# A change to a kernel

A Trainium2 kernel in Tile. Each change is traced through the code before it is run; then its result is given, and at the end why.

## The inputs

From the reference program:

~~~python
D_MODEL = 1024
BATCH = 1
SEQ = 256
DEPTH = 2
N_META = 16
BLOCK_Q = 128
ROPE_THETA = 10000.0
RMS_EPS = 1e-6
DA_HEADS = 8
DA_HEAD_DIM = 64
DSA_HEADS = 16
DSA_HEAD_DIM = 64
IDX_HEADS = 8
IDX_DIM = 64
TOPK_MAX = 256
DSA_QKV = DSA_HEADS * DSA_HEAD_DIM
DSA_SPLITS = [DSA_QKV, 2 * DSA_QKV, 3 * DSA_QKV,
              3 * DSA_QKV + IDX_HEADS * IDX_DIM,
              3 * DSA_QKV + IDX_HEADS * IDX_DIM + IDX_DIM]
DSA_IN_WIDTH = DSA_SPLITS[-1] + IDX_HEADS
ROPE_DIM = 64
BIG_SCORE = 1e30
FFN_HIDDEN = 2816
CONV_WIDTH = 3
N_EVEN = (DEPTH + 1) // 2
N_ODD = DEPTH // 2
D_PLE = 256
D_FF = 2816
EPS = 1e-6
N_NORMS = 5
NEG_BIG = -1e30
F_MIN = 1e-6
LB_MAX = 0.999
A_HEADS = 8
A_HEAD_DIM = 64
A_WIDTH = A_HEADS * A_HEAD_DIM
A_CHUNK = 128
B_HEADS = 4
B_KEY_DIM = 128
B_VAL_DIM = 128
B_KW = B_HEADS * B_KEY_DIM
B_VW = B_HEADS * B_VAL_DIM
B_CHUNK = 64
EVEN_IN = 2 * A_WIDTH + 2 * B_KW + 2 * B_VW
EVEN_OUT = A_WIDTH + B_VW
C_HEADS = 8
C_NOPE = 128
C_ROPE = 64
C_V = 128
def setup_inputs(seed=0):
    out = dict(first_inputs(seed))
    for name, value in second_inputs(seed + 1).items():
        if name != "x":
            out[name + "_2"] = value
    return out
def setup_inputs(seed=0):
    import zlib
    import numpy as np
    out = dict(_drawn_inputs(seed))
    spreads = {}
    factors = {'dsa_norm': 3.073,
     'dsa_idx_k_norm': 4.524,
     'final_norm': 2.771,
     'gmlp_v_norm_2': 8.0,
     'gmlp_b_s_2': 8.0,
     'hgrn_out_norm_2': 8.0,
     'mla_q_a_norm_2': 8.0,
     'mla_kv_a_norm_2': 8.0,
     'mla_q_norm_2': 8.0,
     'mla_k_norm_2': 8.0}
    for name, (base, spread) in spreads.items():
        noise = np.random.default_rng([zlib.crc32(name.encode()), seed]).standard_normal(out[name].shape)
        drawn = base * np.exp(spread * noise) if base else spread * noise
        out[name] = __import__('jax').numpy.asarray(drawn.astype(out[name].dtype))
    for name, factor in factors.items():
        out[name] = (out[name] * factor).astype(out[name].dtype)
    return out
~~~

## The kernel

This version passes the check below. Parts that the changes do not touch are left out, as marked.

~~~python
from contextlib import ExitStack, nullcontext
from functools import wraps
from itertools import chain
import numpy as np
import concourse.bass as bass
from concourse import mybir
F32 = mybir.dt.float32
F32R = mybir.dt.float32r
BF16 = mybir.dt.bfloat16
I32 = mybir.dt.int32
U8 = mybir.dt.uint8
AF = mybir.ActivationFunctionType
OP = mybir.AluOpType
AX = mybir.AxisListType
PSUM = bass.MemoryType.PSUM
NM = 16
TA = 272
TB = 256
NQ = NM - 2
TQ = TA - NQ
KD = 8
# ... lines 22 to 27 left out
def _tiles(w, cols=None, block=1, lead=1):
# ... lines 29 to 31 left out
    if m % 128:
        w = np.concatenate([w, np.zeros((k, 128 - m % 128), w.dtype)], axis=1)
        m = w.shape[1]
    t = w.reshape(k // 128, 128, m // (128 * block), block, 128).transpose(2, 0, 3, 1, 4)
    if lead > 1:
        first = t[:lead].transpose(1, 0, 2, 3, 4).reshape(-1, 128, 128)
        return np.concatenate([first, t[lead:].reshape(-1, 128, 128)], axis=0)
# ... lines 39 to 53 left out
def _group_cols(groups, q, k, v):
    cols = []
    for what, g in map(_step, groups):
        if what == "Q":
            cols += _halves(q + 256 * g, 4) + _halves(k + 256 * g, 4)
        elif what == "V":
            cols += list(range(v + 256 * g, v + 256 * g + 256))
    return cols
def _mla_tiles(d, what, i):
    if what in "KV":
        c = 128 * (what == "V")
        return _tiles(d["mla_w_kv_b_2"][0], [256 * h + c + e for h in range(4 * i, 4 * i + 4) for e in range(128)], 4)
    w = d["mla_w_q_b_2"][0]
    if what == "R":
        return _tiles(w, [192 * h + 128 + e for h in range(8) for e in range(64)], 4)
    return _tiles(w, [192 * i + e for e in range(128)])
def _pairs(a, b):
    k, m = a.shape
    both = np.stack([a.reshape(k, m // 128, 128), b.reshape(k, m // 128, 128)], axis=2)
    return both.reshape(k, 2 * m)
def _pad(w, n):
    return np.concatenate([w, np.zeros((w.shape[0], n - w.shape[1]), w.dtype)], axis=1)
def _plan():
# ... lines 77 to 96 left out
    plan += [
        ("dsa_x", 40, lambda d: _tiles(np.concatenate([
            _pad(d["dsa_w_in"][0][:, 3584:3656], 128),
            d["dsa_w_in"][0][:, _halves(3072, 4) + _halves(3328, 4)]], axis=1), None, 1, 3)),
# ... lines 101 to 105 left out
    plan += [
        ("ev_fq", 64, lambda d: _tiles(np.concatenate([ev(d, 1536, 2048), ev(d, 1024, 1536)], axis=1), None, 1, 3)),
        ("ev_n", 128, lambda d: _tiles(np.concatenate(
            [ev(d, 2048, 2560), ev(d, 512, 1024), ev(d, 2560, 3072), ev(d, 0, 512)], axis=1), None, 4)),
        ("ev_o", 64, lambda d: _tiles(np.roll(d["even_w_out_2"][0], 512, axis=0), None, 1, 3)),
    ]
    plan += glu(0, 1) + pp(0) + ple(0) + pp(1) + glu(1, 0)
    plan += [
        ("ml_in", 48, lambda d: _tiles(np.concatenate([
            d["mla_w_in_2"][0][:, 384:640], _pad(d["mla_w_in_2"][0][:, 640:704], 128),
            d["mla_w_in_2"][0][:, :384]], axis=1), None, 1, 3)),
# ... lines 117 to 124 left out
for _name, _w in (
    ("da_norm", 8), ("dsa_norm", 8), ("ffn_norm", 16), ("final_norm", 8), ("gains", 80), ("conv_w", 264),
    ("conv_b", 88), ("subln", 1), ("idxk", 1), ("lb", 4), ("onorm", 1), ("qa", 3), ("kva", 2), ("lam", 4), ("bs", 8), ("gqk", 2),
):
    COLS[_name] = (_n, _w)
    _n += _w
NCOL = _n
CI, CM, CC, CS, CG, CR, CF, NCST = 0, 128, 256, 528, 800, 1072, 1328, 1360
LINE = 256
TAGS = {"ru": "t0", "s": "t0", "rv": "t1", "z": "t1", "d": "t1", "ra": "t2", "rb_": "t2", "vt": "t3", "sq": "t4",
        "ro0": "t0", "ro1": "t1", "ro2": "t2", "ro3": "t3"}
BUFS = {"t2": 4, "dg": 1}
# ... lines 137 to 143 stand in the diff
    "mla": {"O": -8, "rkv": -30, "T": -15, "rbc": -15, "squares": 80, "rcol": -15, "kr": 50, "rq": -8, "A": -8, "bcast": -50, "K": 30},
    "glu11": {"rbc": -50, "bcast": -30},
    "ple1": {"rcol": -15, "weight": -15},
}
def part(f):
    @wraps(f)
    def moved(self, *a, **k):
        with self.earlier(f.__name__):
            return f(self, *a, **k)
    return moved
def lines(n):
    return -(-n * 4 // LINE) * LINE // 4
class Net:
    def __init__(self, tc, ctx, t, upto=99):
# ... lines 158 to 162 left out
        self.tmp = pool("tmp", 2)
        self.st = pool("st", 6)
# ... lines 165 to 170 left out
        self.pc, self.ps, self.po = [], None, None
# ... lines 172 to 176 left out
        self.held = False
        self.nt = 0
    def earlier(self, what):
        n = EARLIER.get(self.stage, {}).get(what, 0)
        return self.tc.high_priority(n) if n else nullcontext()
    def section(self, what=None):
        self.sec.close()
        if what:
            self.sec.enter_context(self.earlier(what))
    def tt(self, out, a, b, op, eng=None):
        (eng or self.nc.vector).tensor_tensor(out=out, in0=a, in1=b, op=op)
    def t_(self, shape, dt=F32, tag="t", pool=None, line=None):
        self.nt += 1
        pool = pool or self.tmp
        name = f"{tag}_{self.nt}"
        if pool is self.tmp:
            tag = TAGS.get(tag, tag)
        bufs = {"bufs": BUFS[tag]} if pool is self.tmp and tag in BUFS else {}
        if line:
            bufs["align_bytes"] = line
        return pool.tile(shape, dt, name=name, tag=tag, **bufs)
# ... lines 198 to 203 left out
    def sps(self, shape, tag="t"):
        return self.t_(shape, F32, tag, {"t": self.pt, "s": self.ps, "o": self.po}[tag])
    def psum(self, scope, attention, outputs=True):
# ... lines 207 to 209 left out
        self.ps = self.po = None
        self.held = False
        if attention:
            self.ps = pool(f"ps{self.nt}", 2)
        if attention and outputs:
            self.po = pool(f"po{self.nt}", 1)
# ... lines 216 to 218 left out
    def col(self, name, i=0, n=1, p=128, p0=0):
        c = COLS[name][0] + i
        return self.cols[p0:p0 + p, c:c + n]
# ... lines 222 to 230 left out
        self.raw = self.t_([128, G * 128], F32, "raw", self.rawp)
        self.piece(0, min(G, self.left))
    def load_ahead(self):
        now, self.raw = self.raw, self.t_([128, G * 128], F32, "raw", self.rawp)
        self.piece(0, G)
        self.ahead.append(self.raw)
        self.raw = now
# ... lines 238 to 241 left out
    def halves(self):
        q = LINE // 16
        return [self.t_([128, q + GS * 128], F32R, "w" + c, self.spl, LINE // 2)[:, q:] for c in "hl"]
    def ahead_of(self, key):
        self.begin(key)
        for i in (0, GS, 0, GS):
# ... lines 248 to 254 left out
            self.pre.append((h, l))
# ... lines 256 to 282 left out
    def proj(self, x, kt, T):
        p = self.acc()
        for k in range(kt):
            self.mm3(p[:, :T], self.weight(), (x[0][k], x[1][k]), k == 0, k == kt - 1)
        return p[:, :T]
    def projs(self, x, kt, T, n, lead=1, off=None, ready=None):
        off = off or [0] * n
        done = 0
        if lead > 1:
            free = "" if self.held or not self.ps else "sso" if self.po else "ss"
            ps = [self.sps([128, 512], free[i]) if i < len(free) else self.acc() for i in range(lead)]
            for k in range(kt):
                if ready:
                    ready(k)
                for p, f in zip(ps, off):
                    self.mm3(p[:, :T - f], self.weight(), (x[0][k][:, f:], x[1][k][:, f:]), k == 0, k == kt - 1)
            for p, f in zip(ps, off):
                yield p[:, :T - f]
# ... lines 301 to 313 stand in the diff
        if not together:
            for k in range(kt):
                mm(1, k, ws[k])
        return ps
    @part
    def split(self, h, l, src, scale=None):
        nc = self.nc
        if scale is None:
            nc.scalar.copy(out=h, in_=src)
            self.tt(l, src, h.bitcast(F32), OP.subtract)
        else:
            nc.scalar.mul(out=h, in_=src, mul=scale)
# ... lines 326 to 335 stand in the diff
        else:
            v_.tensor_scalar(out=v, in0=ssq, scalar1=plus, scalar2=1.0 / n, op0=OP.add, op1=OP.mult)
        v_.tensor_scalar(out=y.bitcast(I32), in0=v.bitcast(I32), scalar1=-0.5, scalar2=float(0x5F3759DF),
                         op0=OP.mult, op1=OP.add)
        if pooled:
            p = nc.gpsimd
            ts = lambda o, x, s, t: p.tensor_scalar(out=o, in0=x, scalar1=s, scalar2=t, op0=OP.mult, op1=OP.add)
            b = self.t_([128, c], F32, "rsb", self.st)[:k]
            self.tt(a, y, y, OP.mult, p)
            self.tt(a, a, v, OP.mult, p)
            ts(a, a, -0.5 * 0.375, 1.5 * 0.375)
            self.tt(y, a, y, OP.mult, p)
            self.tt(a, y, y, OP.mult, p)
            self.tt(a, a, v, OP.mult, p)
            ts(b, a, 1 / 0.375 ** 2, -10 / 3)
            self.tt(b, b, a, OP.mult, p)
            ts(b, b, 1 / 0.375 ** 2, 5.0)
            self.tt(out, b, y, OP.mult, p)
            return
        self.tt(a, y, y, OP.mult)
        stt(a, a, -0.5 * 0.375, v, OP.mult, OP.mult)
        stt(y, a, 1.5 * 0.375, y, OP.add, OP.mult)
        self.tt(a, y, y, OP.mult)
        stt(a, a, 1 / 0.375 ** 2, v, OP.mult, OP.mult)
        stt(a, a, -10 / 3, a, OP.add, OP.mult)
        stt(out, a, 5.0, y, OP.add, OP.mult)
    @part
    def squares(self, tiles, T, tag="sacc", scale=None, eng=None):
        nc = self.nc
        a = self.t_([128, TA], F32, tag, self.res)[:, :T]
        for k, x in enumerate(tiles):
            q = a if k == 0 else self.t_([128, TA], F32, "sq")[:, :T]
            nc.scalar.activation(out=q, in_=x, func=AF.Square, scale=1.0 if scale is None else scale[k])
# ... lines 369 to 372 left out
    def sums_t(self, a, T):
        n = {TA: 68, TQ: 86, TB: 128}[T]
        p = self.sps([128, T // n])
        a = a if isinstance(a, list) else [a]
        for j in range(T // n):
            for i, b in enumerate(a):
                self.nc.tensor.matmul(p[:n, j:j + 1], b[:, n * j:n * j + n], self.ones[:b.shape[0], :1],
                                      start=i == 0, stop=i == len(a) - 1)
        return p[:n]
    @part
    def rcol(self, a, T, n, tag, pooled=False):
        p = self.sums_t(a, T)
        r = self.t_([128, p.shape[1]], F32, tag, self.res)[:p.shape[0]]
        self.rsqrt(r, p, n, pooled)
        return r
    def diagonal(self, r, T):
        n, c = r.shape[0], r.shape[1]
        d = self.t_([128, T], F32, "dg")[:n].rearrange("p (c t) -> p c t", c=c)
        self.tt(d, self.ident[:n, :n].unsqueeze(1).to_broadcast([n, c, n]),
                r.unsqueeze(2).to_broadcast([n, c, n]), OP.mult)
        return d.rearrange("p c t -> p (c t)")
    def spread(self, d):
        p = self.sps([128, 512])[:, :d.shape[1]]
        self.nc.tensor.matmul(p, self.ones[:d.shape[0]], d, start=True, stop=True)
        return p
    @part
    def bcast(self, r, T):
        return self.spread(self.diagonal(r, T))
    @part
    def rbc(self, a, T, n, tag, pooled=False):
        c = self.rcol(a, T, n, tag + "c", pooled)
        r = self.t_([128, TA], F32, tag, self.res)[:, :T]
        self.nc.vector.tensor_copy(out=r, in_=self.bcast(c, T))
        return r, c
    def operand(self, kt, T, tag="x", pool=None):
        ts = [self.t_([128, kt, lines(T)], F32R, tag + c, pool or self.res, LINE) for c in "hl"]
        return [[t[:, k, :T] for k in range(kt)] for t in ts]
# ... lines 410 to 419 left out
    def setup(self, scope):
        nc, t = self.nc, self.t
        tile = lambda shape, name, dt=F32: self.res.tile(shape, dt, name=name)
        self.ones = tile([128, 128], "ones")
        nc.vector.memset(self.ones, 1.0)
        nc.scalar.activation(out=tile([128, 1], "one"), in_=self.ones[:, :1], func=AF.Exp)
        p = self.sps([128, 512])
        for i in range(12):
            nc.tensor.matmul(p[:, :128], self.ones, self.ones, start=True, stop=True)
# ... lines 429 to 435 left out
        self.raw = self.t_([128, G * 128], F32, "raw", self.rawp)
        self.ahead = [self.raw]
        at = 0
# ... lines 439 to 462 left out
    def rope(self, pool, ps, cr, sr, dst, off=0):
        nc = self.nc
        a, b = ps
        T = TA - off
        cr, sr = cr[:, off:], sr[:, off:]
        out = []
        for x, y, op, nm in ((a, b, OP.subtract, "ra"), (b, a, OP.add, "rb_")):
            u = self.t_([128, TA], F32, "ru")[:, :T]
            v = self.t_([128, TA], F32, "rv")[:, :T]
# ... lines 472 to 475 left out
            out.append(w)
# ... lines 477 to 480 left out
    def v_tile(self, p, r, vn, m):
        vt = self.t_([128, TA], F32, "vt")
        self.tt(vt, p, r, OP.mult)
        q = self.sps([128, 3, 128])
# ... lines 485 to 501 left out
    def weights_t(self, e, wk):
        pa = self.sps([128, 3, 128])
        pb = self.sps([128, 2, 128])
        aT = self.t_([128, 3, 128], F32, "aT", wk)
        bT = self.t_([16, 2, 128], F32, "bT", wk)
# ... lines 507 to 513 left out
    def mix(self, out, w, i, vn, c):
# ... lines 515 to 521 left out
    def out_proj(self, key, o, T, kt=KD, off=0):
        self.begin(key)
        self.held = True
        for m, p in enumerate(self.projs(o, kt, T, KD, 3 if kt == KD else 1)):
            with self.earlier("add"):
                self.tt(self.x[m][:, off:off + T], self.x[m][:, off:off + T], p, OP.add)
    def diff_attention(self, scope):
        nc = self.nc
        pool = scope.enter_context(self.tc.tile_pool(name="da", bufs=1))
        wk = scope.enter_context(self.tc.tile_pool(name="dw", bufs=2))
# ... lines 532 to 536 left out
        first = [next(ps)]
        r, _ = self.rbc([self.squares(self.x[0::2], TA), self.squares(self.x[1::2], TA, "sacc2", None, nc.vector)],
# ... lines 539 to 545 left out
        lp = self.t_([128, 2], F32, "lp", self.st)
        lc = self.col("lam", 0, 4, 64)
        self.tt(lp[:64, 0:1], lc[:, 0:1], lc[:, 1:2], OP.mult)
        self.tt(lp[:64, 1:2], lc[:, 2:3], lc[:, 3:4], OP.mult)
        q = self.sps([128, 2])
        nc.tensor.matmul(q, self.ones[:64, :], lp[:64], start=True, stop=True)
        le = self.t_([128, 2], F32, "le", self.st)
# ... lines 553 to 557 left out
        nc.vector.tensor_scalar(out=g8, in0=self.col("subln"), scalar1=0.8, scalar2=None, op0=OP.mult)
# ... lines 559 to 561 left out
        o = [pool.tile([128, KD, lines(TA)], F32R, name=n, align_bytes=LINE)[:, :, :TA] for n in ("oh", "ol")]
        def norms(po, n, c):
            ss = self.t_([128, c], F32, "oss", self.st)[:n]
            ro = self.t_([128, c], F32, "oro", self.st)[:n]
            sq = self.t_([128, 128], F32, "osq")
# ... lines 567 to 600 left out
        def outputs(g, ws):
            po = self.sps([128, 4, 128], "o")
# ... lines 603 to 642 left out
        def meta_out(h0, p):
# ... lines 644 to 648 left out
            po = self.sps([128, 4, 128], "s")
# ... lines 650 to 661 left out
        p, w, om, on = {}, {}, {}, {}
        for what, i in map(_step, DA):
# ... lines 664 to 697 left out
    def conv_ffn(self, layer, scope):
        nc = self.nc
        pool = scope.enter_context(self.tc.tile_pool(name=f"cf{layer}", bufs=1))
        wk = scope.enter_context(self.tc.tile_pool(name=f"cw{layer}", bufs=2))
        self.psum(scope, False)
        off, TO, pad = (0, TA, 2) if layer == 0 else (NQ, TB, 0)
        T = TA - off
# ... lines 705 to 713 left out
        gs, ready, ps, ys, ss = self.groups(f"up{layer}"), [], {}, {}, {}
        hi = lambda: next(gs, None)
        lo = lambda: ready.extend(next(gs, []))
# ... lines 717 to 725 left out
        def tile(n):
            ps[n] = self.acc()[:, :T]
            for k in range(KD):
                self.mm3(ps[n], ready.pop(0), (x[0][k], x[1][k]), k == 0, k == KD - 1)
# ... lines 730 to 775 left out
    def dsa(self, scope):
        nc = self.nc
        pool = scope.enter_context(self.tc.tile_pool(name="ds", bufs=1))
        wk = scope.enter_context(self.tc.tile_pool(name="sw", bufs=2))
# ... lines 780 to 803 left out
        sq = self.t_([128, TA], F32, "sq")
# ... lines 805 to 856 left out
        sc, es, zs, aTs, bTs, po = {}, {}, {}, {}, {}, {}
# ... lines 858 to 917 left out
        def pairs():
            for g in range(KD + 2):
# ... lines 920 to 930 left out
                if g > 1:
                    self.tt(o[1][:, g - 2, 2:], po.pop(g - 2), o[0][:, g - 2, 2:].bitcast(F32), OP.subtract)
                if 0 < g <= KD:
                    pair_weights(g - 1, *pt)
        def meta(h0):
            s = [self.sps([128, 4, 16], "s")[:2] for _ in range(2)]
# ... lines 937 to 941 left out
            m = self.t_([128, 8], F32, "m0", self.st)[:2]
            z = self.t_([128, 8], F32, "z0", self.st)[:2]
            e = self.t_([128, 8, 16], F32, "e0")[:2]
            bc = lambda v: v.unsqueeze(2).to_broadcast([2, 8, 16])
            for c in range(2):
                mc = m.rearrange("p (h c) -> p h c", c=2)[:, :, c]
                nc.vector.reduce_max(out=mc, in_=s[c], axis=AX.X)
                self.tt(e.rearrange("p (h c) k -> p h c k", c=2)[:, :, c], s[c],
                        mc.unsqueeze(2).to_broadcast([2, 4, 16]), OP.subtract)
            nc.scalar.activation(out=e, in_=e, func=AF.Exp, scale=0.125)
            nc.vector.reduce_sum(out=z, in_=e, axis=AX.X)
# ... lines 953 to 955 left out
        def meta_out(h0, e):
            pt = self.sps([128, 8, 2], "s")[:16]
# ... lines 958 to 961 left out
            po = self.sps([128, 4, 2], "s")
            for i in range(8):
                c = slice(64 * (h0 + i), 64 * (h0 + i) + 64)
                nc.tensor.matmul(po[64 * (i % 2):64 * (i % 2) + 64, i // 2], vn[:16, 0, c], aT[:, i], start=True, stop=True)
            g = slice(h0 // 2, h0 // 2 + 4)
            self.split(o[0][:, g, :2], o[1][:, g, :2], po)
        self.begin("dsa_in")
        ps = self.projs(x, KD, TA, 24, 1, [
            f for what, g in map(_step, DSA) if what in "QV" for f in ([NQ, NQ, 0, 0] if what == "Q" else [0, 0])])
        om = {}
        for what, i in map(_step, DSA):
            if what == "Q":
                for dst, f in ((qT, NQ), (kT, 0)):
                    self.rope(pool, [next(ps), next(ps)], cr, sr, dst[2 * i:2 * i + 2], f)
            elif what == "V":
                for j in range(2):
                    self.v_tile(next(ps), r, vn, 2 * i + j)
            self.section(what)
            if what == "I":
                index(i)
            elif what == "M":
                om[i] = meta(8 * i)
            elif what == "P":
# ... lines 985 to 989 left out
    def gated_rows(self, key, x, h, norm, rest):
        nc, N, LEAD = self.nc, 2 * FT, 2
        gs, ready, ps, ss, done, r = self.groups(key), [], {}, {}, 0, None
        hi = lambda: next(gs, None)
        lo = lambda: ready.extend(next(gs, []))
        def tile(n):
            ps[n] = self.acc()[:, :TB]
            for k in range(KD):
                self.mm3(ps[n], ready.pop(0), (x[0][k], x[1][k]), k == 0, k == KD - 1)
        def steps(n):
            m = n // 2
            if n % 2:
                self.tt(ss[m], ss[m], ps.pop(n), OP.mult)
                return
            if m:
                nc.scalar.copy(out=h[0][m - 1], in_=ss[m - 1])
            if n < N:
                ss[m] = self.t_([128, TA], F32, "s")[:, :TB]
                self.tt(ss[m], ps.pop(n), r, OP.mult)
                nc.scalar.activation(out=ss[m], in_=ss[m], func=AF.Silu)
            if m:
                self.tt(h[1][m - 1], ss[m - 1], h[0][m - 1].bitcast(F32), OP.subtract)
        with self.tc.manual_schedule(engines=self.compute):
            for _ in range(2):
                hi()
                lo()
            for i in range(LEAD):
                ps[i] = self.acc()[:, :TB]
            for k in range(KD):
                for i in range(LEAD):
                    self.mm3(ps[i], ready.pop(0), (x[0][k], x[1][k]), k == 0, k == KD - 1)
                if k % 4 == 3:
                    hi()
                    lo()
            for i, part in enumerate(norm, LEAD):
                r = part()
                hi()
                tile(i)
                lo()
            start = LEAD + len(norm)
            for i in range(start, N):
                hi()
# ... lines 1032 to 1035 left out
                lo()
# ... lines 1037 to 1041 left out
    def glu(self, key, x, r, scope, rest=None):
# ... lines 1043 to 1048 left out
        else:
# ... lines 1050 to 1052 left out
            for m in range(FT):
                pg, pu = next(ps), next(ps)
                self.section("unit")
# ... lines 1056 to 1068 left out
    def first_norm(self):
# ... lines 1070 to 1072 left out
        self.tt(gg, self.col("final_norm", 0, 8), self.col("gains", 0, 8), OP.mult)
# ... lines 1074 to 1077 left out
        for k in range(KD):
            for a, scale in zip(sums, (1.0, self.col("final_norm", k))):
                q = a if k == 0 else self.t_([128, TA], F32, "sq")[:, :TB]
                nc.scalar.activation(out=q, in_=h[k], func=AF.Square, scale=scale)
# ... lines 1082 to 1084 left out
        c2 = self.t_([128, 2], F32, "fc", self.st)
        c = []
        def columns():
            c.append(self.rcol(sums[0], TB, 1024, "rc"))
            v = self.t_([128, 2], F32, "fv", self.st)
            self.tt(v, c[0], self.sums_t(sums[1], TB), OP.mult)
            self.tt(v, v, c[0], OP.mult)
            self.rsqrt(c2, v, 1024)
            self.tt(c2, c2, c[0], OP.mult)
            c.append(self.diagonal(c2, TB))
        def rows():
            nc.vector.tensor_copy(out=r2, in_=self.spread(c[1]))
            return r2
        def residual(k):
            if k == 0:
                nc.vector.tensor_copy(out=r, in_=self.bcast(c[0], TB))
            nc.vector.scalar_tensor_tensor(out=h[k], in0=h[k], scalar=self.col("final_norm", k), in1=r,
# ... lines 1102 to 1104 left out
    def gain(self, layer, j):
        return lambda k: self.col("gains", 40 * layer + 8 * j + k)
    def swiglu(self, layer, j, scope):
        if layer == 0 and j == 0:
            x, r, rest = self.first_norm()
        else:
            rest = None
            x, a = self.next if layer and j == 0 else self.prep(self.gain(layer, 2 * j), TB)
            r, _ = self.rbc(a, TB, 1024, "r")
# ... lines 1114 to 1131 left out
    def last_ple_in(self):
# ... lines 1133 to 1136 left out
        nc.sync.dma_start(out=self.g4.rearrange("p b e -> p (b e)"),
                          in_=self.t["rows"][0:1, 640:1664].to_broadcast([128, 1024]))
    def first_ple(self, scope):
# ... lines 1140 to 1153 left out
        ss, sq, ps, ready = {}, {}, {}, []
        total = self.t_([128, TA], F32, "sacc", self.res)[:, :TB]
        gs = chain(self.groups("pg0"), self.groups("pp1", 4), self.ahead_of("gu10"))
        hi = lambda: next(gs)
        lo = lambda: ready.extend(next(gs))
        LEAD = 4
        def tile(n):
            ps[n] = self.acc()[:, :TB]
            for k in range(KD):
                self.mm3(ps[n], ready.pop(0), (x[0][k], x[1][k]), k == 0, k == KD - 1)
        def gate(m):
            ss[m] = self.t_([128, TA], F32, "s")[:, :TB]
            self.tt(ss[m], ps.pop(m), r, OP.mult)
# ... lines 1167 to 1175 stand in the diff
            for k in range(2):
                w = ready.pop(0)
                for j in range(2):
# ... lines 1179 to 1184 stand in the diff
            for _ in range(2):
                hi()
                lo()
            for i in range(LEAD):
                ps[i] = self.acc()[:, :TB]
            for k in range(KD):
                for i in range(LEAD):
                    self.mm3(ps[i], ready.pop(0), (x[0][k], x[1][k]), k == 0, k == KD - 1)
# ... lines 1193 to 1237 stand in the diff
            self.rsqrt(c, p, 1024)
            d = self.diagonal(c, TB)
            lo()
            for f in copies:
                f()
            p = self.spread(d)
            hi()
            def add(m):
# ... lines 1246 to 1254 left out
            lo()
# ... lines 1256 to 1259 left out
        self.next = o, self.squares(self.x, TB)
# ... lines 1261 to 1263 left out
    def last_ple(self, scope):
# ... lines 1265 to 1268 left out
        r = self.rcol(a, TB, 1024, "rc")
# ... lines 1270 to 1272 left out
        ss = pool.tile([128, 2, 2], F32, name="ss")
        rr = pool.tile([128, 2, 1], F32, name="rr")
        self.begin("pg1")
        for b in range(2):
            ps = self.proj_n(x, KD, b == 0)
            self.section("unit")
            for j in range(2):
# ... lines 1280 to 1283 left out
                nc.scalar.activation(out=q, in_=mm[:, j, b], func=AF.Square, accum_out=ss[:, j, b:b + 1])
                if b == 0:
                    nc.gpsimd.tensor_scalar(out=ss[:, j, :1], in0=ss[:, j, :1], scalar1=1024e-6, scalar2=None, op0=OP.add)
                self.tt(mg[:, j, b], mm[:, j, b], g[:, b], OP.mult)
            self.section()
        for j in range(2):
            self.rsqrt(rr[:, j], ss[:, j, 1:2], 1024, plus=ss[:, j, 0:1])
            for b in range(2):
                p = self.acc() if j else self.sps([128, 512])
# ... lines 1293 to 1302 left out
    def even(self, scope):
        nc = self.nc
        pool = scope.enter_context(self.tc.tile_pool(name="ev", bufs=1))
        wk = scope.enter_context(self.tc.tile_pool(name="ew", bufs=2))
        self.psum(scope, True, False)
        W = 4 * TB
        big = lambda n, dt=F32: pool.tile([128, W], dt, name=n, align_bytes=LINE)
# ... lines 1310 to 1317 left out
        ws = pool.tile([128, 8, 128], F32, name="ws")
        nc.sync.dma_start(out=ws, in_=self.t["wsT"])
        nc.gpsimd.affine_select(out=ws, in_=ws, pattern=[[0, 8], [1, 128]], base=0, channel_multiplier=-1,
                                compare_op=OP.is_ge, fill=0.0)
        vnb = pool.tile([128, 512], F32, name="vnb")
        nc.sync.dma_start(out=vnb, in_=self.t["rows"][0:1, 0:512].to_broadcast([128, 512]))
        self.section()
        x, a = self.prep(self.gain(0, 1), TB)
        r, rc = self.rbc(a, TB, 1024, "r")
        self.section("lb")
        raw = self.col("lb", 0, 4)
        lb = pool.tile([128, 4], F32, name="lbt")
        ls = self.t_([128, 4], F32, "ls", self.st)
        lz = self.t_([128, 4], F32, "lz", self.st)
# ... lines 1332 to 1343 left out
        for h in range(4):
            p = next(ps)
# ... lines 1346 to 1361 left out
        for h in range(4):
            p = next(ps)
# ... lines 1364 to 1368 left out
        ps = self.proj_n(x, KD)
        for j in range(2):
            with self.earlier("vi"):
                nc.scalar.mul(out=vi[:, j], in_=ps[j], mul=rc[:, j:j + 1])
        sc = pool.tile([128, 8, 128], F32, name="sc")
        nc.gpsimd.memset(sc, 0.0)
        qes = [pool.tile([128, W], F32, name=f"qe{i}") for i in range(2)]
        def level(l):
            ke, qe = self.t_([128, W], F32, "lv", wk), qes[l % 2]
            if l < 3:
                n = 32 >> l
                half = lambda t, i: t.rearrange("p (b s i) -> p b s i", s=2, i=n)[:, :, i]
                ref = half(b, 0)[:, :, n - 1:n].to_broadcast([128, W // (2 * n), n])
                self.tt(half(ke, 1), half(b, 1), ref, OP.subtract)
                self.tt(half(ke, 0), ref, half(b, 0), OP.subtract)
                nc.scalar.activation(out=ke, in_=ke, func=AF.Exp)
                if l < 2:
                    self.tt(qe, q, ke, OP.mult)
                else:
                    self.tt(half(qe, 1), half(q, 1), half(ke, 1), OP.mult)
                self.tt(half(ke, 0), half(k, 0), half(ke, 0), OP.mult)
            else:
                v = b.rearrange("p (b i) -> p b i", i=8)
                self.tt(ke.rearrange("p (b i) -> p b i", i=8), v, v[:, :, 3:4].to_broadcast([128, W // 8, 8]), OP.subtract)
                nc.scalar.activation(out=qe, in_=ke, func=AF.Exp)
                nc.scalar.activation(out=ke, in_=ke, func=AF.Exp, scale=-1.0)
                self.tt(qe, q, qe, OP.mult)
                self.tt(ke, k, ke, OP.mult)
            for a in range(2):
                p = self.sps([128, 4, 128], "s")
                for i in range(4):
                    c = slice(128 * (4 * a + i), 128 * (4 * a + i) + 128)
                    nc.tensor.matmul(p[:, i], ke[:, c], qe[:, c], start=True, stop=True)
                nc.vector.copy_predicated(out=sc[:, 4 * a:4 * a + 4],
                                          mask=mk[:, l:l + 1].to_broadcast([128, 4, 128]), data=p)
        mix = pool.tile([128, 2, 1024], F32, name="mix")
        order = ExitStack()
# ... lines 1406 to 1414 stand in the diff
        nc.scalar.activation(out=d, in_=d, func=AF.Exp)
        self.tt(kd, k, d, OP.mult)
        qx = self.t_([128, W], F32, "qx", pool)
        nc.scalar.activation(out=qx, in_=b, func=AF.Exp)
        self.tt(qx, q, qx, OP.mult)
        ebl = pool.tile([128, 4, 4], F32, name="ebl")
        nc.scalar.activation(out=ebl, in_=b.rearrange("p (h c i) -> p h c i", h=4, i=64)[:, :, :, 63], func=AF.Exp)
        self.section("kn")
        kn = pool.tile([128, 2, 4, 128], F32, name="kn")
        for j in range(2):
            p = self.sps([128, 4, 128])
            for h in range(4):
# ... lines 1427 to 1432 stand in the diff
            p = self.sps([128, 4, 128])
            ro = slice(64 * (c % 2), 64 * (c % 2) + 64)
            for h in range(4):
                nc.tensor.matmul(p[:, h], kn[ro, c // 2, h], vi[ro, c // 2, 128 * h:128 * h + 128], start=True, stop=True)
            if c == 0:
                nc.vector.tensor_copy(out=S[1], in_=p)
            else:
                self.tt(S[c + 1], S[c], ebl[:, :, c:c + 1].to_broadcast([128, 4, 128]), OP.mult)
                self.tt(S[c + 1], S[c + 1], p, OP.add)
        self.section()
        ps_g = self.proj_n(x, KD)
        level(2)
# ... lines 1445 to 1467 stand in the diff
                for c in (2 * j, 2 * j + 1):
                    ro = slice(64 * (c % 2), 64 * (c % 2) + 64)
                    nc.tensor.matmul(p[ro, h], sc[:, 2 * h + j, ro], vi[:, j, 128 * h:128 * h + 128],
                                     start=True, stop=(c == 0))
# ... lines 1472 to 1495 stand in the diff
                t = pool.tile([128, 4, TB], F32R, name=f"mo{tag}", tag=tag, align_bytes=LINE)
                part += [t[:, i] for i in range(4)]
        def out_tiles(k0, k1):
            for k in range(k0, k1):
                p = self.sps([128, TB])
                c = (128 * k + 512) % 1024
# ... lines 1502 to 1508 stand in the diff
            nc.scalar.activation(out=u, in_=ps_u[j], func=AF.Gelu_apprx_tanh, scale=rc[:, j:j + 1])
            self.tt(mix[:, j, :512], mix[:, j, :512], u, OP.mult)
        self.section()
        self.begin("ev_o")
        self.held = True
        for m, p in enumerate(self.projs(mo, KD, TB, KD, 3, None, lambda k: k == 4 and out_tiles(4, 8))):
            with self.earlier("add"):
                self.tt(self.x[m], self.x[m], p, OP.add)
        order.close()
    def sincos(self, pool):
# ... lines 1519 to 1532 left out
        def parts(v):
            out = []
            for bits in (10, 10, 10):
                e = 2.0 ** (np.floor(np.log2(abs(v))) - bits + 1)
                c = float(np.trunc(v / e) * e)
                out.append(c)
# ... lines 1539 to 1555 left out
        nc.scalar.activation(out=self.t_([128, 2], F32, "ex", self.st), in_=cos[:, :, 0], func=AF.Exp)
        return cos, sin
    def mla(self, scope):
        nc = self.nc
        pool = scope.enter_context(self.tc.tile_pool(name="ml", bufs=1))
        wk = scope.enter_context(self.tc.tile_pool(name="mw", bufs=2))
# ... lines 1562 to 1566 left out
        nc.sync.dma_start(out=gq, in_=self.t["rows"][0:1, 512:576].to_broadcast([128, 64]))
        nc.sync.dma_start(out=gk, in_=self.t["rows"][0:1, 576:640].to_broadcast([128, 64]))
        gqk = pool.tile([128, 1], F32, name="gqk")
        self.tt(gqk, self.col("gqk", 0), self.col("gqk", 1), OP.mult)
        tabs = []
        for g, n in ((gq, "q"), (gk, "k")):
            g1, g2 = (g[:, i:i + 32].unsqueeze(1).to_broadcast([128, 2, 32]) for i in (0, 32))
            tabs.append([])
            for i, (u, v) in enumerate(((cos, g1), (sin, g2), (cos, g2), (sin, g1))):
                tabs[-1].append(pool.tile([128, 2, 32], F32, name=f"tab{n}{i}"))
# ... lines 1577 to 1579 left out
        r, _ = self.rbc(a, TB, 1024, "r")
# ... lines 1581 to 1583 left out
        for m, p in enumerate(self.projs(x, KD, TB, 6, 3)):
            self.section("c")
            t = self.t_([128, TB], F32, f"c{m}", pool, LINE)
            self.tt(t, p, r, OP.mult)
            c.append(t)
            i = m if m < 2 else m - 1
            if m != 2:
                self.split(co[0][i], co[1][i], t, self.col("kva", m) if m < 2 else self.col("qa", m - 3))
            self.section("rkv")
            if m == 1:
                rkv = self.rcol(self.squares(c, TB, "sacc2"), TB, 256, "rkv")
            self.section()
        self.section("rq")
        rq = self.rcol(self.squares(c[3:], TB), TB, 384, "rq")
# ... lines 1598 to 1604 left out
        p = self.sps([128, 2, 64])
# ... lines 1606 to 1608 left out
        sq = self.t_([128, 128], F32, "osq")
        for j in range(2):
            nc.scalar.activation(out=sq[:, :64], in_=kr[:, j], func=AF.Square, accum_out=skr[:, j:j + 1])
# ... lines 1612 to 1619 left out
        def sums(out, v, n):
            sq = self.t_([128, 512], F32, "em", wk)
            self.tt(sq, v, v, OP.mult, nc.gpsimd)
            nc.vector.reduce_sum(out=out, in_=sq.rearrange("p (h e) -> p h e", h=n), axis=AX.X)
# ... lines 1624 to 1629 left out
        def keys(b):
            ps = self.proj_n(ckv, 2, tag="s" if b else None)
            self.section("K")
            ss = pool.tile([128, 2, 4], F32, name=f"ssk{b}")
            for j in range(2):
                v = kn[j][:, 512 * b:512 * b + 512]
                nc.scalar.mul(out=v, in_=ps[j], mul=rkv[:, j:j + 1])
                if j == 0:
                    sums(ss[:, j], v, 4)
                for i in range(4 * j):
                    sq = self.t_([128, 128], F32, "osq")
                    nc.scalar.activation(out=sq, in_=ps[j][:, 128 * i:128 * i + 128], func=AF.Square,
                                         scale=rkv[:, j:j + 1], accum_out=ss[:, j, i:i + 1])
            self.section("rk")
            rk[b] = pool.tile([128, 2, 4], F32, name=f"rk{b}")
            self.tt(ss, ss, skr.unsqueeze(2).to_broadcast([128, 2, 4]), OP.add)
            flat = lambda t: t.rearrange("p j h -> p (j h)")
            self.rsqrt(flat(rk[b]), flat(ss), 192)
        def keys_t(b):
            kT[b] = pool.tile([128, 4, 2, 128], F32, name=f"kT{b}")
            for j in range(2):
                r = rk[b][:, j].unsqueeze(2)
                v = kn[j][:, 512 * b:512 * b + 512]
                v4 = v.rearrange("p (h e) -> p h e", h=4)
                self.tt(v4, v4, r.to_broadcast([128, 4, 128]), OP.mult)
                p = self.sps([128, 4, 128])
# ... lines 1656 to 1658 left out
            p = self.sps([128, 2, 2, 128])
            for j in range(2):
                v = kn[j][:, 1024 + 256 * b:1280 + 256 * b]
                self.tt(v.rearrange("p (h e) -> p h e", h=4), kr[:, j:j + 1].to_broadcast([128, 4, 64]),
                        rk[b][:, j].unsqueeze(2).to_broadcast([128, 4, 64]), OP.mult)
# ... lines 1664 to 1667 left out
        def turned(i):
            ps = self.proj_n(cq, 3)
            self.section("R")
            for j in range(2):
# ... lines 1672 to 1674 left out
                rot(qr[j].rearrange("p (h e) -> p h e", h=8), 8,
                    [t[:, j:j + 1].to_broadcast([128, 8, 32]) for t in tabs[0]])
        def turned_t(i):
            for j in range(2):
                p = self.sps([128, 4, 128])
                for i in range(4):
                    self.transpose(p[:, i], qr[j][:, 128 * i:128 * i + 128], 128)
                qrT.append(pool.tile([128, 4, 128], F32, name=f"qrT{j}"))
                nc.scalar.copy(out=qrT[j], in_=p)
        def values(b):
            ps = self.proj_n(ckv, 2, tag=None if b else "s")
# ... lines 1686 to 1688 left out
        def queries(h):
# ... lines 1690 to 1692 left out
            if h % 4 == 0:
                pss[g] = self.sps([128, 2, 4])
            qT[h] = self.t_([128, TB], F32, f"q{h}", pool, LINE)
            nc.vector.tensor_copy(out=qT[h], in_=p)
            sq = self.t_([128, TB], F32, "sq")
            nc.scalar.activation(out=sq, in_=p, func=AF.Square)
            for j in range(2):
                nc.tensor.matmul(pss[g][:, j, h % 4:h % 4 + 1], sq[:, 128 * j:128 * j + 128], self.ones[:, :1],
                                 start=True, stop=True)
        def factors(g):
            f[g] = pool.tile([128, 2, 4], F32, name=f"f{g}")
            self.tt(f[g], pss.pop(g), ssr[:, :, 4 * g:4 * g + 4], OP.add)
            self.tt(f[g], f[g], rq2.unsqueeze(2).to_broadcast([128, 2, 4]), OP.mult)
            f2 = f[g].rearrange("p j h -> p (j h)")
            self.rsqrt(f2, f2, 192)
            self.tt(f[g], f[g], rqs.unsqueeze(2).to_broadcast([128, 2, 4]), OP.mult)
        part = [slice(0, 128), slice(128, 384)]
        def pair(g):
            b = g // 2
            ss = [self.sps([128, 512], "s") if g % 2 else self.acc() for _ in range(2)]
            mm = nc.tensor.matmul
            for j in range(2):
                tq = slice(128 * j, 128 * j + 128)
                outs = [s[:, part[j]] for s in ss]
# ... lines 1717 to 1724 left out
            for c in range(2):
                es[2 * g + c] = softmax(2 * g + c, ss[c])
        def softmax(h, s):
            b, i = h // 4, h % 4
            m = self.t_([128, 2], F32, "m", self.st)
            nm = self.t_([128, 2], F32, "nm", self.st)
            z = self.t_([128, 2], F32, "z", self.st)
            e = self.t_([128, 512], F32, "em", wk)
            for j in range(2):
                nc.vector.reduce_max(out=m[:, j:j + 1], in_=s[:, part[j]], axis=AX.X)
            nc.vector.scalar_tensor_tensor(out=nm, in0=m, scalar=-1.0, in1=f[b][:, :, i], op0=OP.mult, op1=OP.mult)
            for j in range(2):
                nc.scalar.activation(out=e[:, part[j]], in_=s[:, part[j]], func=AF.Exp, scale=f[b][:, j, i:i + 1],
                                     bias=nm[:, j:j + 1], accum_out=z[:, j:j + 1])
# ... lines 1739 to 1751 left out
        def outputs(h, aT):
            po = self.sps([128, TB], "o")
# ... lines 1754 to 1760 left out
        es, ws = {}, {}
        do = {"K": keys, "A": keys_t, "R": turned, "B": turned_t, "V": values, "G": queries, "F": factors}
        for what, i in map(_step, MLA):
# ... lines 1764 to 1790 left out
def _layout(d):
# ... lines 1792 to 1804 left out
    col = lambda v: v.reshape(-1, 128).T
# ... lines 1806 to 1813 left out
    ], axis=1)
# ... lines 1815 to 1864 left out
~~~

## The check

Each version is built for the chip and then run in the instruction-level simulator with its race detector on. The run must end, and the outputs must be finite and agree with the reference within bounds. A version can fail by a data race, a semaphore race, a deadlock, NaN or inf, wrong values, a read of memory that it has not written, or a refusal by the build. The simulator fills memory that was never written with NaN and refuses most reads of bytes that still belong to an earlier tile. Tile gives a tile its slot at its first write; tiles of one tag take their slots in the order in which the code first writes them, while other ready work may be reordered; a deadlock over slots is found when the kernel is built.

## Change 1, to the kernel above

~~~diff
--- before.py
+++ after.py
@@ -137,7 +137,7 @@
 EARLIER = {
     "da": {"rbc": -50, "v_tile": 150, "N": 80, "S": 30, "O": 8, "rcol": 50, "lambda": -150, "squares": 80},
     "dsa": {"v_tile": -150, "rbc": -50, "rope0": -30, "I": 30, "key": 50, "M": 30, "rcol": -50, "sums_t": 30},
-    "even": {"rbc": -50},
+    "even": {"rbc": -50, "bcast": -30},
     "glu01": {"rbc": -80, "bcast": -30, "rcol": 150, "sums_t": -150},
     "ple0": {"add": -30, "sums_t": -30, "weight": 80, "bcast": -80, "unit": -30},
     "glu10": {"rbc": -50, "bcast": -80, "rcol": -30, "weight": -150},
@@ -301,13 +301,15 @@
             done = lead
         for f in off[done:]:
             yield self.proj([[t[:, f:] for t in part] for part in x], kt, T - f)
-    def proj_n(self, x, kt, together=True, tag=None):
+    def proj_n(self, x, kt, together=True, tag=None, between=None):
         ps = [self.sps([128, 512], tag) if tag else self.acc() for _ in range(2)]
         def mm(j, k, w):
             s = slice(128 * j, 128 * j + 128)
             self.mm3(ps[j], (x[0][k][:, s], x[1][k][:, s]), w, k == 0, k == kt - 1)
         ws = []
         for k in range(kt):
+            if between:
+                between(k)
             ws.append(self.weight(4))
             for j in range(2 if together else 1):
                 mm(j, k, ws[k])
@@ -326,10 +328,10 @@
             nc.vector.scalar_tensor_tensor(
                 out=l, in0=src, scalar=scale, in1=h.bitcast(F32), op0=OP.mult, op1=OP.subtract)
     @part
-    def rsqrt(self, out, ssq, n, pooled=False, eps=1e-6, plus=None):
+    def rsqrt(self, out, ssq, n, pooled=False, eps=1e-6, plus=None, st=None):
         nc, v_ = self.nc, self.nc.vector
         k, c = out.shape[0], out.shape[1]
-        v, y, a = (self.t_([128, c], F32, "rs" + q, self.st)[:k] for q in "vya")
+        v, y, a = (self.t_([128, c], F32, "rs" + q, st or self.st)[:k] for q in "vya")
         stt = lambda o, x, s, y, p, q: v_.scalar_tensor_tensor(out=o, in0=x, scalar=s, in1=y, op0=p, op1=q)
         if plus is None:
             v_.tensor_scalar(out=v, in0=ssq, scalar1=1.0 / n, scalar2=eps, op0=OP.mult, op1=OP.add)
@@ -1167,9 +1169,9 @@
             nc.scalar.activation(out=ss[m], in_=ss[m], func=AF.Sigmoid)
         def unit(m):
             self.tt(mm[m], ss.pop(m), pr[:, m], OP.mult)
-            sq[m] = total if m == 0 else pool.tile([128, TB], F32, name=f"sq{m}", tag=f"sq{m if m > 5 else m % 2}")
+            sq[m] = total if m == 0 else pool.tile([128, TB], F32, name=f"sq{m}", tag=f"sq{m if m > 3 else m % 2}")
             nc.scalar.activation(out=sq[m], in_=mm[m], func=AF.Square)
-            if 0 < m < 6:
+            if 0 < m < 4:
                 self.tt(total, total, sq[m], OP.add, nc.gpsimd)
         def second(b):
             p = [self.acc() for _ in range(2)]
@@ -1179,6 +1181,8 @@
                     c = slice(128 * j, 128 * j + 128)
                     self.mm3(p[j], (pk[0][k][:, c], pk[1][k][:, c]), w, k == 0, k == 1)
             return [lambda j=j: nc.scalar.copy(out=self.pr1[:, j, b], in_=p[j]) for j in range(2)]
+        gates = (gate(m) for m in range(KD))
+        units = (unit(m) for m in range(KD))
         g, gn = self.gain(0, 4), self.gain(1, 0)
         o = self.operand(KD, TB)
         with self.tc.manual_schedule(engines=self.compute):
@@ -1193,45 +1197,30 @@
                 if k % 2:
                     hi()
                     lo()
-            c = self.rcol(a, TB, 1024, "rc")
-            tile(4)
-            d = self.diagonal(c, TB)
+                if k == 3:
+                    c = self.rcol(a, TB, 1024, "rc")
+                    d = self.diagonal(c, TB)
+                if k == 6:
+                    q = self.spread(d)
+                    nc.vector.tensor_copy(out=r, in_=q)
+            for n, what in ((4, "ggwgu"), (5, "ugwuu"), (6, "gwu"), (7, "gguuw")):
+                hi()
+                tile(n)
+                for f in what:
+                    if f == "w":
+                        lo()
+                    else:
+                        next(gates if f == "g" else units)
+            next(gates)
+            next(units)
+            copies = second(0)
             hi()
-            lo()
-            nc.vector.tensor_copy(out=r, in_=self.spread(d))
-            tile(5)
-            gate(0)
-            gate(1)
-            hi()
-            unit(0)
-            unit(1)
-            lo()
-            tile(6)
-            gate(2)
-            gate(3)
-            hi()
-            unit(2)
-            unit(3)
-            lo()
-            tile(7)
-            gate(4)
-            gate(5)
-            hi()
-            unit(4)
-            unit(5)
-            lo()
-            gate(6)
-            copies = second(0)
-            gate(7)
-            unit(6)
-            unit(7)
-            hi()
-            for f in copies:
-                f()
             lo()
             hi()
             lo()
-            p = self.sums_t([total, sq[6], sq[7]], TB)
+            for f in copies:
+                f()
+            p = self.sums_t([total] + [sq[m] for m in range(4, KD)], TB)
             copies = second(1)
             hi()
             c = self.t_([128, 2], F32, "rc", self.res)
@@ -1406,9 +1395,8 @@
         order.enter_context(self.tc.manual_schedule(engines={mybir.EngineType.PE}))
         ps_v = self.proj_n(x, KD)
         level(0)
-        level(1)
         self.section("decay")
-        kd = self.t_([128, W], F32, "lv", wk)
+        kd = pool.tile([128, W], F32, name="kd", tag="f", align_bytes=LINE)
         d = kd
         bv = b.rearrange("p (c i) -> p c i", i=64)
         self.tt(d.rearrange("p (c i) -> p c i", i=64), bv[:, :, 63:64].to_broadcast([128, 16, 64]), bv, OP.subtract)
@@ -1427,6 +1415,8 @@
                 s = TB * h + 128 * j
                 self.transpose(p[:, h], kd[:, s:s + 128], 128)
             nc.scalar.copy(out=kn[:, j], in_=p)
+        self.section()
+        level(1)
         self.section("S")
         S = [None] + [pool.tile([128, 4, 128], F32, name=f"S{c}") for c in (1, 2, 3)]
         for c in range(3):
@@ -1445,23 +1435,35 @@
         level(3)
         self.section("av")
         av = pool.tile([128, 2, 512], F32, name="av")
+        ss = pool.tile([128, 2, 8], F32, name="gss")
+        rv = pool.tile([128, 2, 8], F32, name="grv")
         for j in range(2):
             v = av[:, j]
             nc.scalar.activation(out=v, in_=ps_v[j], func=AF.Gelu_apprx_tanh, scale=rc[:, j:j + 1])
             sq = self.t_([128, 512], F32, "gu", wk)
             self.tt(sq, v, v, OP.mult, nc.gpsimd)
-            ss = self.t_([128, 8], F32, "gss", self.st)
-            rv = self.t_([128, 8], F32, "grv", self.st)
-            nc.vector.reduce_sum(out=ss, in_=sq.rearrange("p (h e) -> p h e", h=8), axis=AX.X)
-            self.rsqrt(rv, ss, 64)
+            nc.vector.reduce_sum(out=ss[:, j], in_=sq.rearrange("p (h e) -> p h e", h=8), axis=AX.X)
+        self.rsqrt(rv.rearrange("p j h -> p (j h)"), ss.rearrange("p j h -> p (j h)"), 64, st=pool)
+        for j in range(2):
+            v = av[:, j]
             v3 = v.rearrange("p (h e) -> p h e", h=8)
-            self.tt(v3, v3, rv.unsqueeze(2).to_broadcast([128, 8, 64]), OP.mult)
+            self.tt(v3, v3, rv[:, j].unsqueeze(2).to_broadcast([128, 8, 64]), OP.mult)
             self.tt(v, v, vnb, OP.mult, nc.gpsimd)
         self.section("gate")
         gate = pool.tile([128, 2, 512], F32, name="gate")
         for j in range(2):
             nc.scalar.activation(out=gate[:, j], in_=ps_g[j], func=AF.Silu, scale=rc[:, j:j + 1])
+        self.section("mixed")
+        for j in range(2):
+            p = self.sps([128, 8, 64])
+            for h in range(8):
+                nc.tensor.matmul(p[:, h], ws[:, h], av[:, j, 64 * h:64 * h + 64], start=True, stop=True)
+            self.tt(mix[:, j, :512].rearrange("p (h e) -> p h e", h=8), p,
+                    self.col("bs", 0, 8).unsqueeze(2).to_broadcast([128, 8, 64]), OP.add)
         self.section("out")
+        ss = pool.tile([128, 8], F32, name="hss")
+        ro_ = pool.tile([128, 8], F32, name="hro")
+        po = []
         for j in range(2):
             p = self.acc().rearrange("p (h e) -> p h e", h=4)
             for h in range(4):
@@ -1472,24 +1474,18 @@
                     if c:
                         nc.tensor.matmul(p[ro, h], qx[:, TB * h + 64 * c:TB * h + 64 * c + 64], S[c][:, h],
                                          start=False, stop=True)
-            ss = self.t_([128, 4], F32, "hss", self.st)
-            ro_ = self.t_([128, 4], F32, "hro", self.st)
             sq = self.t_([128, 128], F32, "osq")
             for h in range(4):
-                nc.scalar.activation(out=sq, in_=p[:, h], func=AF.Square, accum_out=ss[:, h:h + 1])
-            self.rsqrt(ro_, ss, 128)
-            w = mix[:, j, 512:]
-            self.tt(w.rearrange("p (h e) -> p h e", h=4), p, ro_.unsqueeze(2).to_broadcast([128, 4, 128]), OP.mult)
-            self.tt(w, w, gate[:, j], OP.mult)
-        self.section("mixed")
+                nc.scalar.activation(out=sq, in_=p[:, h], func=AF.Square, accum_out=ss[:, 4 * j + h:4 * j + h + 1])
+            po.append(p)
+        nc.scalar.activation(out=pool.tile([128, 1], F32, name="gel"), in_=self.ones[:, :1], func=AF.Gelu_apprx_tanh)
+        self.rsqrt(ro_, ss, 128, st=pool)
         for j in range(2):
-            p = self.sps([128, 8, 64])
-            for h in range(8):
-                nc.tensor.matmul(p[:, h], ws[:, h], av[:, j, 64 * h:64 * h + 64], start=True, stop=True)
-            self.tt(mix[:, j, :512].rearrange("p (h e) -> p h e", h=8), p,
-                    self.col("bs", 0, 8).unsqueeze(2).to_broadcast([128, 8, 64]), OP.add)
+            for h in range(4):
+                nc.vector.scalar_tensor_tensor(out=mix[:, j, 512 + 128 * h:640 + 128 * h], in0=po[j][:, h],
+                                               scalar=ro_[:, 4 * j + h:4 * j + h + 1],
+                                               in1=gate[:, j, 128 * h:128 * h + 128], op0=OP.mult, op1=OP.mult)
         self.section()
-        ps_u = self.proj_n(x, KD)
         mo = [[], []]
         for part, tags in zip(mo, (("f", "k"), ("ml", "b"))):
             for tag in tags:
@@ -1502,7 +1498,7 @@
                 for j in range(2):
                     self.transpose(p[:, 128 * j:128 * j + 128], mix[:, j, c:c + 128], 128)
                 self.split(mo[0][k], mo[1][k], p, self.col("onorm") if k < 4 else None)
-        out_tiles(0, 4)
+        ps_u = self.proj_n(x, KD, between=lambda k: k == 6 and out_tiles(0, 4))
         self.section("u")
         for j in range(2):
             u = self.t_([128, 512], F32, "gu", wk)
~~~

### Trace

1. Hunks in order.
- `EARLIER["even"]` gains a `bcast` priority.
- `proj_n` gains `between`, a callback run before each `self.weight(4)`.
- `rsqrt` gains `st`, the pool for its `rsv`, `rsy` and `rsa` tiles.
- `unit` in `first_ple`: `sq` tags become sq1, sq0, sq1, sq4, sq5, sq6, sq7. The running sum covers m = 1 to 3.
- `gates` and `units` are lazy generators over `gate(m)` and `unit(m)`.
- The schedule in `first_ple` is rewritten. The column factor moves to k == 3, its spread to k == 6, and the strings drive gates, units and `lo`. The copies move later, and `sums_t` takes five tiles.
- `even`: `kd` moves to tag `f`, `level(1)` comes after `kn`, the `av` statistics are batched, and "mixed" comes before "out". The output norm is batched with `scalar_tensor_tensor`, a Gelu on a `gel` tile is added, and `out_tiles(0, 4)` runs inside the `ps_u` projection.

2. `bcast` priority. `high_priority(-30)` only moves ready work. `rbc` copies out of the tile that `bcast` returns, so the data edge remains. Nothing breaks here.

3. `between`. At k == 6 `out_tiles(0, 4)` transposes mix columns c = 512, 640, 768, 896, the half written from `po`. It does not need `ps_u`, whose product feeds columns 0 to 511. The transposes write `self.sps([128, TB])` tiles, which are different tiles from the two `acc()` tiles being accumulated, so they share no bank with them and clear none of their bits. The two groups in `ps_u` stay valid.

4. `rsqrt(st=pool)`. The first call has c = 2 * 8 = 16, the second c = 8, on tags with one slot each. The second call's `v` waits for the first call's final `stt`, which depends on nothing later. `rv` and `ss` flatten to [128, 16]. All bytes are written: j = 0 and 1 by `reduce_sum`, and `hss` columns 4j+h = 0..7 by `accum_out`.

5. `kd` under tag `f`. Every printed line after this point in `even` reads `b`, `k`, `q` and `kd`, never `f`. The lines that consumed `f` are left out. The later `mo` tile of tag `f` waits for `kd`, whose last reads are the transposes into `kn`. Tag `lv` now carries only `ke` of levels 0 to 3 on two slots. Level order 0, 1, 2, 3 on `sc` is kept.

6. `scalar_tensor_tensor` reads `po[j][:, h]` from PSUM, `gate` from SBUF and a [128, 1] scalar from SBUF. That is one PSUM tensor input, which the Trainium skill's PSUM page allows for VectorE. The value p * ro * gate equals the removed pair of multiplies. `gel` is written and never read.

7. Weight counts in `first_ple`. The lead consumes 4 tiles per k and loads a group every second k, which fits groups of eight. Calls of `hi`/`lo`: 2 at the start, 4 in the k loop, 4 in the string loop, 2 after `second(0)`, 1 spanning `second(1)` and 1 around the adds: 14. The removed text also has 14. Each string has exactly one "w". Before `tile(4)` there are 48 - 32 = 16 ready tiles and 8 are taken; the following "w" restores 16. No empty pop.

8. Gate and unit counts. Gates: 3 in "ggwgu", 1 in "ugwuu", 1 in "gwu", 2 in "gguuw", 1 by `next(gates)`: 8. Units: 1, 3, 1, 2, 1: 8. `ps[m]` exists for each gate: g2 after tile(4), g4 after tile(6), g6 and g5 by tile(7), g7 after it. The row `r` is written at k == 6, before g0.

9. `sq` lifetimes. sq1 (m=1) is read by the gpsimd add before m=3 takes the slot; that add waits on nothing later. Tiles sq4 to sq7 stay until `sums_t`, each with its own tag. Two more 1 KiB tiles are needed; the pool total cannot be formed from the printed lines.

10. Slots of `ss[m]`. `gate(m)` runs `ss[m] = self.t_([128, TA], F32, "s")[:, :TB]`. No pool is given, so `pool = pool or self.tmp`; `TAGS["s"]` is "t0"; `BUFS` has only "t2" and "dg"; `self.tmp = pool("tmp", 2)`. So the tag has two slots. A slot is taken at `self.tt(ss[m], ps.pop(m), r, OP.mult)` on vector, and given back after `self.tt(mm[m], ss.pop(m), pr[:, m], OP.mult)` in `unit(m)`, also on vector. Does the new order ever hold three?

11. Walk of the order.
- n = 4: g0 takes slot A, g1 takes slot B, then "w", then g2 needs a third slot while ss[0] and ss[1] are both unread by their units. u0 comes only after g2.
- n = 5, were it reached: u1, then g3 with ss[2] live, giving two; then u2, u3.
- n = 6: g4, u4, one live.
- n = 7: g5, g6, two live, then u5, u6. Last: g7, u7.
Only the first trip exceeds two. The removed order was gate 0, gate 1, unit 0, unit 1, gate 2, never above two.

12. Could the scheduler put unit(0) ahead of gate(2)? The block is under `self.tc.manual_schedule(engines=self.compute)`, which holds those engines to code order. The definition of `self.compute` is in lines left out; its name and the hand-interleaved hi/lo/gate/unit order indicate that vector is included. Both g2's multiply and u0's multiply are vector instructions. g2's first write waits for ss[0] to be released, the release waits for u0, and u0 stands behind g2 in the same ordered stream. That is a cycle independent of timing. Other users of "t0" in this block cannot add a slot.

13. Remaining places: `hi()` now precedes `tile(n)`, so three weight groups are live or the splitting waits on PE. PE does not wait on that split for `tile(4)`, since its weights were lowered in the k loop, so no cycle arises. `dg` has one slot: d from k == 3 is read by the spread at k == 6, well before the second `diagonal`.

14. Weighing. The changes in `even` close on the printed lines, apart from the unseen readers of `f`. The slot cycle at gate(2) in `first_ple` holds on every schedule that keeps vector in code order, and it would be met while the kernel is being built, before any value is computed. The forecast is a deadlock over tag "t0"; the only escape is vector lying outside `self.compute`.

Verdict before the run: it deadlocks (chance of passing: 6 in 100).

### Result

The version deadlocked.

~~~text
DeadlockException: Deadlock detected!
Tile s_2262_15218 (needed by I-15219, InstTensorTensor from kernel.py::187) is waiting for a slot of tag 't0' of pool 'tmp' (bufs=2); all of that tag's slots are held by s_2260_15211, s_2261_15214.
Tile raw_2288_15402 (needed by I-15403, InstDMACopy from kernel.py::239) is waiting for a slot of tag 'raw' of pool 'raw' (bufs=3); all of that tag's slots are held by raw_2256_15181, raw_2267_15267, raw_2280_15365.
If the tiles on a line above must be live at the same time, raise bufs= for their tag or give some of them another tag.
  line 1857, in kernel: build(nc, arrays)
  line 1849, in build: with tile.TileContext(nc) as tc:
~~~

## Trying a fix

Steps 10 to 12 found it: s_2260 and s_2261 fill both slots of tag t0, and s_2262 is the third gate ahead of the first unit. The raw_2288 line is likely the queue stalled behind it. The repair puts that unit first, without another buffer.

~~~diff
--- before.py
+++ after.py
@@ -1204,5 +1204,5 @@
                     q = self.spread(d)
                     nc.vector.tensor_copy(out=r, in_=q)
-            for n, what in ((4, "ggwgu"), (5, "ugwuu"), (6, "gwu"), (7, "gguuw")):
+            for n, what in ((4, "ggwug"), (5, "ugwuu"), (6, "gwu"), (7, "gguuw")):
                 hi()
                 tile(n)
~~~

With u0 before g2, live ss tiles never exceed two: g0 g1 u0 g2 u1 g3 u2 u3, then g4 u4, g5 g6 u5 u6, g7 u7. Eight gates, eight units and the weight counts stay as they were, and no memory is added. The remaining risk is a later slot wait, a space total or a wrong value that this deadlock hid; the printed orders show none, so passing is likely. Chance of passing: 86 in 100.

The patched version passed the check.

The run confirms the cause and the forecast. The patch cures the fault for the check: unit 0 now frees a slot before gate 2 takes one, and no more order is added than the two slots of t0 require. It gives up gate 2 running ahead of unit 0 and keeps the rest of the change. The other hunks passed only together, and the patched version was not run on a chip. The printed strings show no other place to mend.

## Why change 1 failed

The rule, from the code and the message: one tag may not need more live tiles than it has slots, and under `manual_schedule(engines=self.compute)` a later unit cannot move ahead to free one. The same `ss` line passed before the change because the order was gate 0, gate 1, unit 0, unit 1, gate 2.

On a chip. The build stops while the instructions are being ordered, so no program exists and nothing reaches a chip.

The trace in hindsight. The trace's forecast of a deadlock was right. Steps 10 to 12 decided it, and they hold. One side step is wrong in a detail: step 4 has the second call's `v` wait for the first call's final `stt`, but that line reads `a` and `y`; the last reader of `v` is `stt(a, a, 1 / 0.375 ** 2, v, OP.mult, OP.mult)`, two lines earlier. Its conclusion stands, since that reader depends on nothing later either. The counts hold on a recount: 14 `hi`/`lo` pairs, 8 gates and 8 units.

Step 7's "groups of eight" rests on `GS`, which is left out. Step 12 inferred that `self.compute` includes vector; the deadlock fits that. Step 5 could not see the earlier readers of tag `f`, and step 9 could not form the pool total. The patched version passed with those hunks in place, so both doubts are settled for the check. Step 13's staging order passed too.

To carry over. When a change reorders hand-scheduled producers and consumers, count the live tiles of each tag at every first write against its slots, after mapping the name through any tag table and default pool.
